# A change to a kernel

A Trainium2 kernel in Tile for eight cores. Each change is traced through the code before it is run; then its result is given, and at the end why.

## The inputs

From the reference program:

~~~python
D_MODEL = 1024
BATCH = 1
SEQ = 1024
DEPTH = 2
GRID_W = 64
CTX_LEN = 256
EPS = 1e-6
ROPE_BASE = 10000.0
Q_BLOCK = 128
MLA_HEADS = 8
MLA_NOPE = 64
MLA_ROPE = 32
MLA_V = 64
Q_LORA = 256
KV_LORA = 128
MLA_WIDTH = MLA_HEADS * MLA_V
LRU_HEADS = 4
LRU_WIDTH = 256
LRU_BLOCK = LRU_WIDTH // LRU_HEADS
CONV_W = 4
LRU_C = 8.0
SGU_GROUPS = 4
SGU_WIDTH = 256
SGU_GROUP_DIM = SGU_WIDTH // SGU_GROUPS
CHUNK = 128
MIX_WIDTH = MLA_WIDTH + LRU_WIDTH + SGU_WIDTH
IN_SIZES = (Q_LORA, KV_LORA, MLA_ROPE, LRU_WIDTH, LRU_WIDTH, SGU_WIDTH, SGU_WIDTH)
IN_WIDTH = sum(IN_SIZES)
IN_SPLITS = tuple(int(s) for s in np.cumsum(IN_SIZES)[:-1])
D_FF_RAW = -(-8 * D_MODEL // 3)
D_FF = (D_FF_RAW + 255) // 256 * 256
kernel_name = 'hybrid_mla_rglru_sgu_dit_block'
F32 = jnp.float32
~~~

The reference program's inputs, by name, type and shape, before any split over the cores:

~~~text
x: bfloat16 [1, 1024, 1024]
c: bfloat16 [1, 1024]
ctx: bfloat16 [1, 256, 1024]
c_ctx: bfloat16 [1024]
norm1: bfloat16 [2, 1024]
norm2: bfloat16 [2, 1024]
w_ada: bfloat16 [2, 1024, 6144]
b_ada: bfloat16 [2, 6144]
w_in: bfloat16 [2, 1024, 1440]
q_a_norm: bfloat16 [2, 256]
w_q_b: bfloat16 [2, 256, 768]
kv_a_norm: bfloat16 [2, 128]
w_kv_b: bfloat16 [2, 128, 1024]
conv_w: bfloat16 [2, 4, 256]
conv_b: bfloat16 [2, 256]
lru_w_r: bfloat16 [2, 2, 4, 64, 64]
lru_b_r: bfloat16 [2, 2, 256]
lru_w_i: bfloat16 [2, 2, 4, 64, 64]
lru_b_i: bfloat16 [2, 2, 256]
lru_lam: bfloat16 [2, 2, 256]
sgu_norm: bfloat16 [2, 256]
sgu_w: bfloat16 [2, 4, 128, 128]
sgu_b: bfloat16 [2, 4, 128]
out_norm: bfloat16 [2, 1024]
w_out: bfloat16 [2, 1024, 1024]
w_ffn_in: bfloat16 [2, 1024, 5632]
w_ffn_out: bfloat16 [2, 2816, 1024]
final_norm: bfloat16 [1024]
~~~

## The kernel

This version passes the check below. Parts that the changes do not touch are left out, as marked.

~~~python
import numpy as np
import concourse.bass as bass
from concourse import mybir
F32 = mybir.dt.float32
BF = mybir.dt.bfloat16
HF = mybir.dt.float16
AF = mybir.ActivationFunctionType
OP = mybir.AluOpType
AX = mybir.AxisListType
CORES = ("core_a", "core_b", "hbm")
EPS = 1e-6
NC_ = 32
NX = 128
T = NC_ + NX
CONVW = 163
def input_shard_spec():
    return {
        "x": (None, CORES, None),
        "w_ada": (None, None, CORES),
        "b_ada": (None, CORES),
    }
def _rope_tables():
    half = 16
    t = np.arange(1024)
    row = (t // 64).astype(np.float32)
    col = (t % 64).astype(np.float32)
    freq = (10000.0 ** (-np.arange(0, half, 2, dtype=np.float32) / half)).astype(np.float32)
    ar = row[:, None] * freq
    ac = col[:, None] * freq
    ang = np.concatenate([ar, ar, ac, ac], axis=-1).astype(np.float32)
    return np.ascontiguousarray(np.stack([np.cos(ang).T, np.sin(ang).T], axis=1)).astype(np.float32)
def kernel(tc, ins, outs):
# ... lines 33 to 35 left out
    pid = nc.partition_id()
    rope_d = nc.inline_tensor(_rope_tables(), name="rope_tab")
    id_d = nc.inline_tensor(np.eye(128, dtype=np.float32), name="ident_tab")
# ... lines 39 to 42 left out
    const = pool("const")
    wts = pool("wts")
    chunks = pool("chunks", 14)
    act = pool("act")
    rot = pool("rot", 2)
    rot3 = pool("rot3", 3)
    ps = es.enter_context(tc.psum_pool(name="ps", bufs=4))
    ps2 = es.enter_context(tc.psum_pool(name="ps2", bufs=2))
    ident_f = const.tile([128, 128], F32, name="ident_f")
    nc.scalar.dma_start(out=ident_f[:], in_=id_d[:, :])
    vec0 = const.tile([28, 128], BF, name="vec0")
    nc.scalar.dma_start(out=vec0[0:8, :], in_=ins["c"][:, :].rearrange("o (n p) -> (o n) p", p=128))
    nc.scalar.dma_start(out=vec0[8:16, :], in_=ins["c_ctx"][:].rearrange("(n p) -> n p", p=128))
    bada = const.tile([1, 2, 768], BF, name="bada")
    xin = act.tile([128, 1024], BF, name="xin", tag="att")
    nc.sync.dma_start(out=xin[:], in_=ins["x"][0, :, :])
    cin = act.tile([32, 1024], BF, name="cin", tag="attc")
    nc.sync.dma_start(out=cin[:], in_=ins["ctx"][0, bass.ds(pid * 32, 32), :])
    nc.scalar.dma_start(out=bada[:], in_=ins["b_ada"][:, :].rearrange("(o l) f -> o l f", o=1))
    wada = []
    for l in range(2):
        wa = []
        for q in range(3):
            ch = chunks.tile([128, 8, 256], BF, name="fin_t", tag="fin")
            nc.sync.dma_start(out=ch[:], in_=ins["w_ada"][l, :, 256 * q:256 * (q + 1)].rearrange("(k p) f -> p k f", p=128))
            wa.append(ch)
        wada.append(wa)
        if l == 0:
            cch = act.tile([128, 1024], BF, name="cch", tag="asq")
            nc.sync.dma_start(out=cch[:], in_=ins["ctx"][0, bass.ds((pid // 4) * 128, 128), :])
    vecs = const.tile([110, 128], BF, name="vecs")
    col = {}
    r = 0
    for name, n in (("norm1", 8), ("norm2", 8), ("out_norm", 8), ("q_a_norm", 2), ("kv_a_norm", 1),
                    ("conv_w", 8), ("conv_b", 2), ("lru_b_r", 4), ("lru_b_i", 4), ("lru_lam", 4), ("sgu_norm", 2)):
        ap = ins[name]
        if len(ap.shape) == 3:
            src = ap[:, :, :].rearrange("l a (n p) -> (l a n) p", p=128)
        else:
            src = ap[:, :].rearrange("l (n p) -> (l n) p", p=128)
        nc.scalar.dma_start(out=vecs[r:r + 2 * n, :], in_=src)
        for l in range(2):
            col[name, l] = r + l * n
        r += 2 * n
    nc.scalar.dma_start(out=vecs[r:r + 8, :], in_=ins["final_norm"][:].rearrange("(n p) -> n p", p=128))
    col["final_norm", 0] = r
    ropet = const.tile([96, 2, T], F32, name="ropet")
    nc.scalar.dma_start(out=ropet[64:96, :, NC_:], in_=rope_d[:, :, bass.ds(pid * 128, 128)])
    nc.vector.memset(ropet[64:96, 0:1, 0:NC_], 1.0)
    nc.vector.memset(ropet[64:96, 1:2, 0:NC_], 0.0)
    def load_weights(l):
        w = {}
        w["in"] = {}
        for c0, c1 in ((256, 416), (416, 672), (0, 256), (672, 928), (928, 1184), (1184, 1440)):
            ch = chunks.tile([128, 8, c1 - c0], BF, name="win_t", tag="fin")
            nc.sync.dma_start(out=ch[:], in_=ins["w_in"][l, :, c0:c1].rearrange("(k p) f -> p k f", p=128))
            for c in range(c0, c1, 32):
                w["in"][c] = (ch, c - c0)
        w["q"] = wts.tile([128, 2, 768], BF, name="w_q_t", tag="w_q")
        nc.sync.dma_start(out=w["q"][:], in_=ins["w_q_b"][l, :, :].rearrange("(k p) f -> p k f", p=128))
        w["kv"] = wts.tile([128, 1024], BF, name="w_kv_t", tag="w_kv")
        nc.sync.dma_start(out=w["kv"][:], in_=ins["w_kv_b"][l, :, :])
        w["sg"] = wts.tile([128, 4, 128], BF, name="w_sg_t", tag="w_sg")
        nc.sync.dma_start(out=w["sg"][:], in_=ins["sgu_w"][l, :, :, :].rearrange("g p q -> p g q"))
        bd = wts.tile([128, 2, 2, 2, 128], BF, name="bd_t", tag="bd")
        nc.gpsimd.memset(bd[:], 0.0)
        for gi, nm in enumerate(("lru_w_r", "lru_w_i")):
            for hf in range(2):
                for d in range(2):
                    nc.sync.dma_start(
                        out=bd[64 * hf:64 * hf + 64, gi, d, :, 64 * hf:64 * hf + 64],
                        in_=ins[nm][l, d, :, :, :].rearrange("(t f) i j -> f i t j", f=2)[hf],
                    )
        w["bd"] = bd
        bsb = wts.tile([128, 2, 128], BF, name="bsb_t", tag="bsb")
        for g in range(4):
            nc.sync.dma_start(
                out=bsb[64 * (g % 2):64 * (g % 2) + 64, g // 2, :],
                in_=ins["sgu_b"][l, g:g + 1, :].to_broadcast([64, 128]),
            )
        w["bsb"] = bsb
        w["out"] = []
        for j in (3, 2, 0, 1):
            ch = chunks.tile([128, 2, 1024], BF, name="wo_t", tag="fin")
            nc.sync.dma_start(out=ch[:], in_=ins["w_out"][l, 256 * j:256 * (j + 1), :].rearrange("(k p) f -> p k f", p=128))
            w["out"].append((j, ch))
        w["out"] = dict(w["out"])
        w["fin"] = []
        for j in range(11):
            pair = []
            for hlf in range(2):
                ch = chunks.tile([128, 8, 256], BF, name="fin_t", tag="fin")
                nc.sync.dma_start(
                    out=ch[:],
                    in_=ins["w_ffn_in"][l, :, 2816 * hlf + 256 * j:2816 * hlf + 256 * (j + 1)].rearrange("(k p) f -> p k f", p=128),
                )
                pair.append(ch)
            w["fin"].append(pair)
        w["fout"] = []
        for j in range(11):
            fo = chunks.tile([128, 2, 1024], BF, name="fout_t", tag="fin")
            nc.sync.dma_start(out=fo[:], in_=ins["w_ffn_out"][l, 256 * j:256 * (j + 1), :].rearrange("(k p) f -> p k f", p=128))
            w["fout"].append(fo)
        return w
    ident_b = const.tile([128, 128], BF, name="ident_b")
    nc.vector.tensor_copy(ident_b[:], ident_f[:])
    ident_h = const.tile([128, 128], HF, name="ident_h")
    nc.vector.tensor_copy(ident_h[:], ident_f[:])
    epst = const.tile([128, 1], F32, name="epst")
    nc.vector.memset(epst[:], EPS)
    set_a = lambda: nc.scalar.preload_act_table_set("natural_log_exp_and_others")
    two = const.tile([128, 1], F32, name="two")
    nc.vector.memset(two[:], 2.0)
    mhalf = const.tile([128, 4], F32, name="mhalf")
    nc.vector.memset(mhalf[:], -0.5)
    ones = {}
    for dim in (1024, 512, 256, 128):
        o = const.tile([128, 128], BF, name=f"ones{dim}")
        nc.gpsimd.memset(o[:], 1.0 / dim)
        ones[dim] = o
    cps = ps.tile([128, 16], BF, name="cps", tag="mm")
    nc.tensor.transpose(cps[:], vec0[0:16, :], ident_b[0:16, 0:16])
    csil = const.tile([128, 8, 2], HF, name="csil")
    nc.scalar.activation(csil[:].rearrange("p k w -> p w k"), cps[:].rearrange("p (w k) -> p w k", w=2), AF.Silu)
    one2 = const.tile([1, 2], HF, name="one2")
    nc.vector.memset(one2[:], 1.0)
    colv = const.tile([128, 110], F32, name="colv")
    vps = ps.tile([128, 110], BF, name="vps", tag="mm")
    nc.tensor.transpose(vps[:], vecs[:], ident_b[0:110, 0:110])
    nc.vector.tensor_copy(colv[:], vps[:])
    def C(name, l, i=0):
        k = col[name, l] + i
        return colv[:, k:k + 1]
    mods = []
    def modulation(l):
        mine = act.tile([2, 768], HF, name="ada_mine", tag="ptc")
        every = act.tile([2, 8, 768], HF, name="ada_every", tag="ga")
        for f in range(3):
            aps = ps.tile([2, 256], F32, name="aps", tag="mm")
            for k in range(8):
                nc.tensor.matmul(aps[:], csil[:, k, :], wada[l][f][:, k, :], start=(k == 0), stop=False)
            nc.tensor.matmul(aps[:], one2[:], bada[:, l, 256 * f:256 * (f + 1)], start=False, stop=True)
            nc.vector.tensor_copy(mine[:, 256 * f:256 * (f + 1)], aps[:])
        with tc.collective(replica_groups=groups, shared_outs=[every[:]], sems=1) as cc:
            (recv,) = cc.sems
            inc = cc.remote_dma_broadcast_einops(every[:], mine[:], remote_sem=recv, repeat="R p f -> S p R f")
            cc.wait_inc(recv, inc, acquire=[every[:]])
        mps = ps.tile([128, 48, 2], HF, name="mps", tag="mm")
        ev = every[:].rearrange("p r (a b) -> p (r a) b", b=128)
        for t in range(48):
            nc.tensor.transpose(mps[:, t, :], ev[:, t, :], ident_h[0:2, 0:2])
        mod = const.tile([128, 2, 6, 8], F32, name=f"mod{l}")
        nc.vector.tensor_copy(mod[:].rearrange("p w m t -> p (m t) w"), mps[:])
        ab = const.tile([128, 2, 2, 8], F32, name=f"ab{l}")
        for ni, (nm, kind) in enumerate((("norm1", 1), ("norm2", 4))):
            g = colv[:, col[nm, l]:col[nm, l] + 8]
            for w_ in range(2):
                nc.vector.scalar_tensor_tensor(ab[:, ni, w_, :], mod[:, w_, kind, :], 1.0, g, OP.add, OP.mult)
        return mod, ab
    lam = const.tile([128, 2, 4], F32, name="lam")
    for l in range(2):
        nc.vector.tensor_copy(lam[:, l, :], colv[:, col["lru_lam", l]:col["lru_lam", l] + 4])
    set_a()
    lama = const.tile([128, 2, 4], F32, name="lama")
    nc.scalar.activation(lama[:], lam[:], AF.Abs)
    lame = const.tile([128, 2, 4], F32, name="lame")
    nc.scalar.activation(lame[:], lama[:], AF.Exp, scale=-1.0)
    laml = const.tile([128, 2, 4], F32, name="laml")
    nc.scalar.activation(laml[:], lame[:], AF.Ln, bias=1.0)
    sp4 = const.tile([128, 2, 4], F32, name="sp4")
    nc.vector.tensor_scalar(sp4[:], lam[:], -1.0, 0.0, OP.mult, OP.max)
    nc.vector.tensor_tensor(sp4[:], sp4[:], laml[:], OP.add)
    nc.vector.tensor_scalar(sp4[:], sp4[:], 4.0, None, OP.mult)
    sp4n = const.tile([128, 2, 4], F32, name="sp4n")
    nc.vector.tensor_scalar(sp4n[:], sp4[:], -1.0, None, OP.mult)
    hb = const.tile([128, 2, 2, 4], F32, name="hb")
    for l in range(2):
        for gi, nm in enumerate(("lru_b_r", "lru_b_i")):
            nc.vector.tensor_scalar(hb[:, l, gi, :], colv[:, col[nm, l]:col[nm, l] + 4], 0.5, None, OP.mult)
    xT = const.tile([128, 8, T], F32, name="xT")
    xps = ps.tile([128, 8, 128], BF, name="xps", tag="mm")
    for k in range(8):
        nc.tensor.transpose(xps[:, k, :], xin[:, 128 * k:128 * (k + 1)], ident_b[:])
    nc.vector.tensor_copy(xT[:, :, NC_:], xps[:])
    xps2 = ps.tile([128, 8, 32], BF, name="xps2", tag="mm")
    for k in range(8):
        nc.tensor.transpose(xps2[:, k, :], cin[:, 128 * k:128 * (k + 1)], ident_b[0:32, 0:32])
    nc.vector.tensor_copy(xT[:, :, 0:NC_], xps2[:])
    def rstd_of(sq, ntile, dim, n, name):
        m = ps.tile([128, n], F32, name="ms_ps", tag="mm")
        for k in range(ntile):
            nc.tensor.matmul(m[:], ones[dim][:], sq[:, k, :], start=(k == 0), stop=(k == ntile - 1))
        rs = rot.tile([128, n], F32, name="rs_t", tag=f"rs{n}")
        nc.scalar.activation(rs[:], m[:], AF.Ln, bias=epst[:, 0:1])
        nc.scalar.activation(rs[:], rs[:], AF.Exp, scale=-0.5)
        return rs
    def norm_mod(src, n, ni, l, segs, dst, tg, xn=None):
        sq = act.tile([128, 8, n], BF, name="sq_t", tag="sqm")
        nc.scalar.activation(sq[:, 0:4, :], src[:, 0:4, :], AF.Square)
        nc.vector.tensor_tensor(sq[:, 4:8, :], src[:, 4:8, :], src[:, 4:8, :], OP.mult)
        rs = rstd_of(sq, 8, 1024, n, "n")
        if xn is None:
            xn = act.tile([128, 8, n], HF, name="xn_t", tag=f"xn{tg}")
        mod, ab = mods[l]
        for hlf in range(2):
            s = slice(4 * hlf, 4 * hlf + 4)
            nc.vector.tensor_tensor(xn[:, s, :], src[:, s, :], rs[:].unsqueeze(1).to_broadcast([128, 4, n]), OP.mult)
            for k in range(4 * hlf, 4 * hlf + 4):
                for c0, c1, w_ in segs:
                    a = ab[:, ni, w_, k:k + 1]
                    b = mod[:, w_, 3 * ni, k:k + 1]
                    if c1 - c0 >= 128:
                        nc.vector.tensor_scalar(dst[:, k, c0:c1], xn[:, k, c0:c1], a, b, OP.mult, OP.add)
                    else:
                        nc.scalar.activation(dst[:, k, c0:c1], xn[:, k, c0:c1], AF.Identity, bias=b, scale=a)
    KT = const.tile([97, 8, 1280], HF, name="KT", tag="KT")
    nc.gpsimd.memset(KT[96:97, :, :], 1.0)
    V = const.tile([128, 10, 8, 65], HF, name="V")
    nc.gpsimd.memset(V[:, :, :, 64:65], 1.0)
    halo = const.tile([128, 10, 12], HF, name="halo")
    nc.gpsimd.memset(halo[:], 0.0)
    SA = const.tile([128, 4, 17], F32, name="SA")
    nc.gpsimd.memset(SA[:], 0.0)
    SB = const.tile([128, 4, 17], F32, name="SB")
    nc.gpsimd.memset(SB[:], 0.0)
    SCALE = 1.0 / float(np.sqrt(96.0))
    def layer(l, w):
        last = l == 1
        mod, ab = mods[l]
        win = w["in"]
        Q0 = NC_ if last else 0
        NQ = T - Q0
        wkr = wts.tile([128, 8, 32], BF, name="wkr", tag="wkr")
        wch, wo_ = win[384]
        src = wch[:, :, wo_:wo_ + 32].rearrange("p k (b s e) -> p k b s e", b=2, s=2)
# ... lines 278 to 281 left out
        wqr = wts.tile([128, 2, 8, 32], BF, name="wqr", tag="wqr")
# ... lines 283 to 288 left out
        w["k"] = wts.tile([128, 512], BF, name="w_k_t", tag="w_k")
        nc.gpsimd.tensor_copy(w["k"][:].rearrange("p (h c) -> p h c", c=64), w["kv"][:].rearrange("p (h c) -> p h c", c=128)[:, :, 0:64])
        wsT = wts.tile([128, 4, 128], BF, name="wsT", tag="wsT")
        wps = ps.tile([128, 4, 128], BF, name="wps", tag="mm")
# ... lines 293 to 297 left out
        hT = act.tile([128, 8, T], HF, name="hT", tag="hT")
        norm_mod(xT, T, 0, l, ((NC_, T, 0), (0, NC_, 1)), hT, "m")
        def proj(c0, m, n0=0, tag="mm", pp=None, po=0):
            p = (pp or ps).tile([128, T - n0], F32, name="proj_ps", tag=tag)
            wt, off = win[c0]
            for k in range(8):
                nc.tensor.matmul(p[po:po + m, :], wt[:, k, off:off + m], hT[:, k, n0:], start=(k == 0), stop=(k == 7))
            return p
        snd = act.tile([128, T + 12], HF, name="snd", tag="snd")
        skr = act.tile([96, T], HF, name="skr", tag="skr")
        gath = act.tile([128, 8, T + 12], HF, name="gath", tag="gath")
        gkr = act.tile([96, 8, T], HF, name="gkr", tag="gkr")
        kvp = proj(256, 128)
        kva = act.tile([128, T], F32, name="kva", tag="kva")
        nc.vector.tensor_copy(kva[:], kvp[:])
        sqk = act.tile([128, 1, T], BF, name="sqk", tag="sqk")
        nc.scalar.activation(sqk[:, 0, :], kvp[:], AF.Square)
        krp = ps.tile([96, 2, T], F32, name="krp", tag="mm")
        for i_, wt in enumerate((wch[:, :, wo_:wo_ + 32], wkr[:])):
            for k in range(8):
                nc.tensor.matmul(krp[64:96, i_, :], wt[:, k, :], hT[:, k, :], start=(k == 0), stop=(k == 7))
        kt1 = act.tile([96, 2, T], F32, name="kt1", tag="kt1")
        nc.vector.tensor_tensor(kt1[64:96, :, :], krp[64:96, :, :], ropet[64:96, :, :], OP.mult)
        nc.vector.tensor_tensor(skr[64:96, :], kt1[64:96, 0, :], kt1[64:96, 1, :], OP.add)
        rsk = rstd_of(sqk, 1, 128, T, "k")
        nc.vector.scalar_tensor_tensor(snd[:, 0:T], kva[:], C("kv_a_norm", l), rsk[:], OP.mult, OP.mult)
        xe = act.tile([128, 2, 166], F32, name="xe", tag="xe")
# ... lines 325 to 332 left out
        with tc.collective(replica_groups=groups, shared_outs=[gath[:], gkr[:]], sems=1) as cc:
            (recv,) = cc.sems
            inc = cc.remote_dma_broadcast_einops(gkr[64:96, :, :], skr[64:96, :], remote_sem=recv, repeat="R p f -> S p R f")
            inc += cc.remote_dma_broadcast_einops(gath[:], snd[:], remote_sem=recv, repeat="R p f -> S p R f")
            cc.wait_inc(recv, inc, acquire=[gath[:], gkr[:]])
        qa = act.tile([128, 2, T], F32, name="qa", tag="qa")
        sqq = act.tile([128, 2, T], BF, name="sqq", tag="sqq")
# ... lines 340 to 344 left out
        qan = act.tile([128, 2, T], HF, name="qan", tag="qan")
        for t in range(2):
            nc.vector.scalar_tensor_tensor(qan[:, t, :], qa[:, t, :], C("q_a_norm", l, t), rsq[:], OP.mult, OP.mult)
        qT = act.tile([97, 8, T], HF, name="qT", tag="qT")
        for h0, nh in ((0, 3), (3, 3), (6, 2)):
            qp = ps.tile([96, nh, T], F32, name="qps", tag="mm")
            rp = ps.tile([96, nh, T], F32, name="rps", tag="mm")
# ... lines 352 to 360 left out
            t1 = rot.tile([96, 3, T], F32, name="qt1", tag="qt1", bufs=1)
            t2 = rot.tile([96, 3, T], F32, name="qt2", tag="qt2", bufs=1)
            cosb = ropet[64:96, 0:1, :].to_broadcast([32, nh, T])
            sinb = ropet[64:96, 1:2, :].to_broadcast([32, nh, T])
            nc.vector.tensor_tensor(t1[64:96, 0:nh, :], qp[64:96, :, :], cosb, OP.mult)
            nc.vector.tensor_tensor(t2[64:96, 0:nh, :], rp[64:96, :, :], sinb, OP.mult)
            nc.vector.tensor_tensor(qT[64:96, h0:h0 + nh, :], t1[64:96, 0:nh, :], t2[64:96, 0:nh, :], OP.add)
        if not last:
            cc3 = act.tile([128, 3, 8, 128], HF, name="cc3", tag="ga")
            ccT = cc3[:, 0, :, :]
            cps_ = ps.tile([128, 8, 128], BF, name="cc_ps", tag="mm")
            for k in range(8):
                nc.tensor.transpose(cps_[:, k, :], cch[:, 128 * k:128 * (k + 1)], ident_b[:])
            nc.vector.tensor_copy(ccT, cps_[:])
            hcc = cc3[:, 1, :, :]
            norm_mod(ccT, 128, 0, l, ((0, 128, 1),), hcc, "c", cc3[:, 2, :, :])
        gr = act.tile([128, 2, NQ], F32, name="gr", tag="gr")
        su = act.tile([128, 2, NQ], F32, name="su", tag="su")
        def spatial_in(h_ap):
            p = ps.tile([128, 256], F32, name="sv_ps", tag="mm")
            for k in range(8):
                nc.tensor.matmul(p[:], h_ap(k), win[1184][0][:, k, :], start=(k == 0), stop=(k == 7))
            gv = rot.tile([128, 4, 64], F32, name="gv", tag="gv")
            nc.scalar.activation(gv[:].rearrange("p g c -> p (g c)"), p[:], AF.Gelu_apprx_tanh)
            gq = rot.tile([128, 4, 64], F32, name="gq", tag="gq")
            nc.vector.tensor_tensor(gq[:], gv[:], gv[:], OP.mult)
            gs = rot.tile([128, 4], F32, name="gs", tag="gs")
# ... lines 388 to 390 left out
            vg = rot.tile([128, 4, 64], HF, name="vg", tag="vg")
# ... lines 392 to 397 left out
        sp = act.tile([128, 2, NQ], F32, name="sp", tag="sp")
        parts = [(vgx, wsT[:], w["bsb"][:], NC_ - Q0, 128)]
        if not last:
            vgc = spatial_in(lambda k: hcc[:, k, :])
            wsc = act.tile([128, 4, 32], BF, name="wsc", tag="wsc")
            nc.vector.tensor_copy(wsc[:], wsT[:, :, bass.ds((pid % 4) * 32, 32)])
            bsc = act.tile([128, 2, 32], BF, name="bsc", tag="bsc")
            nc.vector.tensor_copy(bsc[:], w["bsb"][:, :, bass.ds((pid % 4) * 32, 32)])
            parts.append((vgc, wsc[:], bsc[:], 0, 32))
        for vg, ws, bs, c0, n in parts:
            for t in range(2):
                p = ps.tile([128, n], F32, name="sgu_ps", tag="mm")
# ... lines 410 to 412 left out
                tmp = rot.tile([128, 128], F32, name="sgt", tag="sgt")
                nc.vector.scalar_tensor_tensor(tmp[:, 0:n], p[:], C("sgu_norm", l, t), bs[:, t, :], OP.mult, OP.add)
                nc.vector.tensor_tensor(sp[:, t, c0:c0 + n], tmp[:, 0:n], su[:, t, c0:c0 + n], OP.mult)
        yT = act.tile([128, 8, NQ], HF, name="yT", tag="yT")
        def merge2(src, row, name):
            s2 = act.tile([128, 2, NQ], BF, name="m2sq", tag="m2sq" + name)
            nc.vector.tensor_tensor(s2[:], src[:], src[:], OP.mult)
            rs = rstd_of(s2, 2, 256, NQ, name)
            for t in range(2):
                nc.vector.scalar_tensor_tensor(yT[:, row + t, :], src[:, t, :], C("out_norm", l, row + t), rs[:], OP.mult, OP.mult)
# ... lines 423 to 429 left out
        xc = act.tile([128, 2, CONVW], HF, name="xc", tag="xc")
        for t in range(2):
            acc = rot.tile([128, CONVW], F32, name="cacc", tag="cacc")
            nc.vector.tensor_scalar(acc[:], xe[:, t, 0:CONVW], C("conv_w", l, t), C("conv_b", l, t), OP.mult, OP.add)
            for k in range(1, 4):
                o = xc[:, t, :] if k == 3 else acc[:]
                nc.vector.scalar_tensor_tensor(o, xe[:, t, k:k + CONVW], C("conv_w", l, 2 * k + t), acc[:], OP.mult, OP.add)
        tri = act.tile([128, 2, 4, CONVW], F32, name="tri", tag="tri")
        aT = act.tile([128, 4, CONVW], F32, name="aT", tag="aT")
        bT = act.tile([128, 4, CONVW], F32, name="bT", tag="bT")
        tnh = act.tile([128, 4, CONVW], F32, name="tnh", tag="tnh")
        for d in range(2):
            for t in range(2):
                p = ps.tile([128, 2, CONVW], F32, name="gate_ps", tag="mm")
# ... lines 444 to 453 left out
        l2 = act.tile([128, 4, CONVW], F32, name="l2", tag="hl")
# ... lines 455 to 467 left out
        SEG = ((0, NC_), (35, CONVW))
        summ = act.tile([128, 2, 2, 4], F32, name="summ", tag="summ")
        lsum = act.tile([128, 2, 4], F32, name="lsum", tag="lsum")
        for s, (c0, c1) in enumerate(SEG):
            nc.vector.tensor_reduce(lsum[:, s, :], tri[:, 0, :, c0:c1], AX.X, OP.add)
            nc.vector.scalar_tensor_tensor(lsum[:, s, :], lsum[:, s, :], float(c1 - c0), sp4n[:, l, :], OP.add, OP.mult)
        nc.scalar.activation(summ[:, 0, :, :], lsum[:], AF.Exp)
        def scan(dt, s, o, init):
            c0, c1 = SEG[s]
            a_, b_ = aT[:, dt, c0:c1], bT[:, dt, c0:c1]
            if dt >= 2:
                a_, b_, o = a_[:, ::-1], b_[:, ::-1], o[:, ::-1]
            nc.vector.tensor_tensor_scan(o, a_, b_, init, OP.mult, OP.add)
        hl = act.tile([128, 4, CONVW], F32, name="hl", tag="hl")
# ... lines 482 to 484 left out
        for s, (c0, c1) in enumerate(SEG):
            nc.vector.tensor_copy(summ[:, 1, s, 0:2], hl[:, 0:2, c1 - 1:c1].rearrange("p a b -> p (a b)"))
            nc.vector.tensor_copy(summ[:, 1, s, 2:4], hl[:, 2:4, c0:c0 + 1].rearrange("p a b -> p (a b)"))
        stp = ps.tile([16, 128], F32, name="stp", tag="mm")
        nc.tensor.transpose(stp[:], summ[:].rearrange("p a s d -> p (a s d)"), ident_f[:])
        ssnd = act.tile([16, 128], F32, name="ssnd", tag="ssnd")
        nc.vector.tensor_copy(ssnd[:], stp[:])
        sall = act.tile([16, 8, 128], F32, name="sall", tag="tri")
        with tc.collective(replica_groups=groups, shared_outs=[sall[:]], sems=1) as cc:
            (recv,) = cc.sems
            inc = cc.remote_dma_broadcast_einops(sall[:], ssnd[:], remote_sem=recv, repeat="R p f -> S p R f")
            cc.wait_inc(recv, inc, acquire=[sall[:]])
        gps = ps.tile([128, 8, 2, 2, 4], F32, name="gps", tag="mm")
        for r_ in range(8):
# ... lines 499 to 505 left out
        pre = act.tile([128, 4, 17], F32, name="pre", tag="pre")
        nc.vector.tensor_tensor_scan(pre[:].rearrange("p a b -> p (a b)"), SA[:].rearrange("p a b -> p (a b)"),
                                     SB[:].rearrange("p a b -> p (a b)"), 0.0, OP.mult, OP.add)
        car = act.tile([128, 4, 2], F32, name="car", tag="car")
# ... lines 510 to 512 left out
        hh = act.tile([128, 4, NQ], F32, name="hh", tag="tnh")
# ... lines 514 to 517 left out
        rec = act.tile([128, 2, NQ], F32, name="rec", tag="hl")
# ... lines 519 to 526 left out
        lctx = act.tile([128, 8, NC_], HF, name="lctx", tag="lctx")
        nc.gpsimd.tensor_copy(lctx[:], gath[:, :, 0:NC_])
        lcf = lctx[:].rearrange("p r c -> p (r c)")
        for i_ in range(4):
            for c0, n, src in ((0, 256, lcf), (256, 512, gath[:, 0:4, NC_:T]), (768, 512, gath[:, 4:8, NC_:T])):
                p = ps.tile([128, n], F32, name="kp", tag="mm")
# ... lines 533 to 535 left out
        for kt in range(10):
            src = lcf[:, 128 * kt:128 * kt + 128] if kt < 2 else gath[:, kt - 2, NC_:T]
            p = ps.tile([128, 512], F32, name="vp", tag="mm")
# ... lines 539 to 542 left out
        mxp = act.tile([128, 8, 3], F32, name="mxp", tag="mxp")
        mx = act.tile([128, 8], HF, name="mx", tag="mx")
        for h in range(8):
            for ci, (c0, n) in enumerate(((0, 512), (512, 512), (1024, 256))):
                p = ps.tile([128, n], F32, name="sc", tag="mm")
# ... lines 548 to 550 left out
        for hq in range(2):
            mrow = ps.tile([97, 4, 128], F32, name="mrow", tag="mm")
# ... lines 553 to 556 left out
        if not last:
            mxc = act.tile([128, 2], HF, name="mxc", tag="mxc")
            for i_ in range(2):
                p = ps.tile([128, 256], F32, name="scc", tag="mm")
# ... lines 561 to 563 left out
            mcr = ps.tile([97, 8, 32], F32, name="mcr", tag="mm")
# ... lines 565 to 568 left out
        att = act.tile([128, 8, 64], F32, name="att", tag="att")
        den = act.tile([128, 8], F32, name="den", tag="den")
        def finish(o, n, q, at_, dn_):
            nc.vector.reciprocal(dn_[0:n, 4 * q:4 * q + 4], o[0:n, :, 64:65].rearrange("p h o -> p (h o)"))
            nc.vector.tensor_tensor(at_[0:n, 4 * q:4 * q + 4, :], o[0:n, :, 0:64],
                                    dn_[0:n, 4 * q:4 * q + 4].unsqueeze(2).to_broadcast([n, 4, 64]), OP.mult)
        for hq in range(2):
            o = ps2.tile([128, 4, 65], F32, name="pv_ps", tag="pv")
            for hh_ in range(4):
                h = 4 * hq + hh_
                pt = rot.tile([128, 10, 128], BF, name="pt", tag="pt")
                for k0, kn in ((0, 4), (4, 4), (8, 2)):
                    p = ps2.tile([128, 4, 128], F32, name="st", tag="st")
# ... lines 582 to 589 left out
        if not last:
            attc = act.tile([32, 8, 64], F32, name="attc", tag="attc")
            denc = act.tile([32, 8], F32, name="denc", tag="denc")
            ptc = act.tile([128, 8, 2, 32], BF, name="ptc", tag="ptc")
            p = ps2.tile([128, 8, 2, 32], F32, name="stc", tag="st")
# ... lines 595 to 598 left out
            for hq in range(2):
                o = ps2.tile([32, 4, 65], F32, name="pvc", tag="pv")
# ... lines 601 to 606 left out
        for at_, n, c0 in todo:
            af = at_[:].rearrange("p h c -> p (h c)")
            sq = act.tile([128, 512], F32, name="asq", tag="asq")
            asum = rot.tile([128, 1], F32, name="asum", tag="asum")
# ... lines 611 to 613 left out
            an = rot.tile([128, 512], HF, name="an", tag="an")
            nc.vector.tensor_scalar(an[0:n, :], af, asum[0:n, :], None, OP.mult)
            tp = ps.tile([128, 4, n], HF, name="atp", tag="mm")
            for k in range(4):
                nc.tensor.transpose(tp[:, k, :], an[0:n, 128 * k:128 * k + 128], ident_h[0:n, 0:n])
            for k in range(4):
                nc.vector.tensor_scalar(yT[:, k, c0:c0 + n], tp[:, k, :], C("out_norm", l, k), None, OP.mult)
        segs = [(NC_, T, 0)] + ([] if last else [(0, NC_, 1)])
        korder = (6, 7, 4, 5, 0, 1, 2, 3)
        for m in range(8):
            p = ps.tile([128, NQ], F32, name="wo_ps", tag="mm")
            for i_, k in enumerate(korder):
                nc.tensor.matmul(p[:], w["out"][k // 2][:, k % 2, 128 * m:128 * m + 128], yT[:, k, :], start=(i_ == 0), stop=(i_ == 7))
            for c0, c1, w_ in segs:
                nc.vector.scalar_tensor_tensor(xT[:, m, c0:c1], p[:, c0 - Q0:c1 - Q0], mod[:, w_, 2, m:m + 1], xT[:, m, c0:c1], OP.mult, OP.add)
        h2 = act.tile([128, 8, NQ], HF, name="h2", tag="hT")
        norm_mod(xT[:, :, Q0:], NQ, 1, l, [(a - Q0, b - Q0, w_) for a, b, w_ in segs], h2, "m")
        ga = act.tile([128, 22, NQ], BF, name="ga", tag="ga")
        for j in range(22):
            p = ps.tile([128, 2, NQ], F32, name="ff_ps", tag="mm")
            for u in range(2):
                ch = w["fin"][j // 2][u]
                for k in range(8):
                    nc.tensor.matmul(p[:, u, :], ch[:, k, 128 * (j % 2):128 * (j % 2) + 128], h2[:, k, :], start=(k == 0), stop=(k == 7))
            sg = rot.tile([128, NQ], F32, name="sg", tag="sg")
            nc.scalar.activation(sg[:], p[:, 0, :], AF.Silu)
            nc.vector.tensor_tensor(ga[:, j, :], sg[:], p[:, 1, :], OP.mult)
        for m in range(8):
            p = ps.tile([128, NQ], F32, name="fo_ps", tag="mm")
            for j in range(22):
                nc.tensor.matmul(p[:], w["fout"][j // 2][:, j % 2, 128 * m:128 * m + 128], ga[:, j, :], start=(j == 0), stop=(j == 21))
            for c0, c1, w_ in segs:
                nc.vector.scalar_tensor_tensor(xT[:, m, c0:c1], p[:, c0 - Q0:c1 - Q0], mod[:, w_, 5, m:m + 1], xT[:, m, c0:c1], OP.mult, OP.add)
    mods.append(modulation(0))
    w0 = load_weights(0)
    mods.append(modulation(1))
    layer(0, w0)
    layer(1, load_weights(1))
    set_a()
    xf = xT[:, :, NC_:]
    sq = act.tile([128, 8, 128], BF, name="fsq", tag="sqm")
# ... lines 655 to 657 left out
    fin = act.tile([128, 8, 128], BF, name="fin_o", tag="xnm")
    for k in range(8):
        nc.vector.scalar_tensor_tensor(fin[:, k, :], xf[:, k, :], C("final_norm", 0, k), rs[:], OP.mult, OP.mult)
    fps = ps.tile([128, 8, 128], BF, name="fps", tag="mm")
    for k in range(8):
        nc.tensor.transpose(fps[:, k, :], fin[:, k, :], ident_b[:])
    omine = act.tile([128, 1024], BF, name="omine", tag="att")
    nc.vector.tensor_copy(omine[:], fps[:].rearrange("p k c -> p (k c)"))
    oall = const.tile([128, 8, 1024], BF, name="oall", tag="KT")
    with tc.collective(replica_groups=groups, shared_outs=[oall[:]], sems=1) as cc:
        (recv,) = cc.sems
        inc = cc.remote_dma_broadcast_einops(oall[:], omine[:], remote_sem=recv, repeat="R p f -> S p R f")
        cc.wait_inc(recv, inc, acquire=[oall[:]])
    nc.sync.dma_start(out=out[0, :, :].rearrange("(r p) f -> p r f", r=8), in_=oall[:])
    es.close()
~~~

## The check

Each version is built for the chip and then run in the instruction-level simulator with its race detector on. The run must end, and the outputs must be finite and agree with the reference within bounds. A version can fail by a data race, a semaphore race, a deadlock, NaN or inf, wrong values, a read of memory that it has not written, or a refusal by the build. The simulator fills memory that was never written with NaN and refuses most reads of bytes that still belong to an earlier tile. Tile gives a tile its slot at its first write; tiles of one tag take their slots in the order in which the code first writes them, while other ready work may be reordered; a deadlock over slots is found when the kernel is built.

## Change 1, to the kernel above

~~~diff
--- before.py
+++ after.py
@@ -1,6 +1,7 @@
 import numpy as np
 import concourse.bass as bass
 from concourse import mybir
+SYNC = mybir.DependencyInfo(mybir.DependencyClass.Sync, mybir.DependencyReason.DATA)
 F32 = mybir.dt.float32
 BF = mybir.dt.bfloat16
 HF = mybir.dt.float16
@@ -48,60 +49,73 @@
     rot3 = pool("rot3", 3)
     ps = es.enter_context(tc.psum_pool(name="ps", bufs=4))
     ps2 = es.enter_context(tc.psum_pool(name="ps2", bufs=2))
+    bulk_hist = []
+    def bulk(out, in_, after=None):
+        d = nc.sync.dma_start(out=out, in_=in_)
+        if len(bulk_hist) >= 3:
+            tc.add_manual_dep(d.ins, bulk_hist[-3].ins.name, SYNC, reason="few loads in flight")
+        if after is not None:
+            tc.add_manual_dep(d.ins, after.ins.name, SYNC, reason="message first")
+        bulk_hist.append(d)
+        return d
+    vec0 = const.tile([32, 128], BF, name="vec0")
+    nc.scalar.dma_start(out=vec0[0:8, :], in_=ins["c"][:, :].rearrange("o (n p) -> (o n) p", p=128))
+    nc.sync.dma_start(out=vec0[8:16, :], in_=ins["c_ctx"][:].rearrange("(n p) -> n p", p=128))
     ident_f = const.tile([128, 128], F32, name="ident_f")
-    nc.scalar.dma_start(out=ident_f[:], in_=id_d[:, :])
-    vec0 = const.tile([28, 128], BF, name="vec0")
-    nc.scalar.dma_start(out=vec0[0:8, :], in_=ins["c"][:, :].rearrange("o (n p) -> (o n) p", p=128))
-    nc.scalar.dma_start(out=vec0[8:16, :], in_=ins["c_ctx"][:].rearrange("(n p) -> n p", p=128))
-    bada = const.tile([1, 2, 768], BF, name="bada")
-    xin = act.tile([128, 1024], BF, name="xin", tag="att")
-    nc.sync.dma_start(out=xin[:], in_=ins["x"][0, :, :])
-    cin = act.tile([32, 1024], BF, name="cin", tag="attc")
-    nc.sync.dma_start(out=cin[:], in_=ins["ctx"][0, bass.ds(pid * 32, 32), :])
-    nc.scalar.dma_start(out=bada[:], in_=ins["b_ada"][:, :].rearrange("(o l) f -> o l f", o=1))
-    wada = []
-    for l in range(2):
+    nc.gpsimd.dma_start(out=ident_f[:], in_=id_d[:, :])
+    def load_ada(l):
         wa = []
         for q in range(3):
             ch = chunks.tile([128, 8, 256], BF, name="fin_t", tag="fin")
-            nc.sync.dma_start(out=ch[:], in_=ins["w_ada"][l, :, 256 * q:256 * (q + 1)].rearrange("(k p) f -> p k f", p=128))
+            bulk(ch[:], ins["w_ada"][l, :, 256 * q:256 * (q + 1)].rearrange("(k p) f -> p k f", p=128))
             wa.append(ch)
-        wada.append(wa)
-        if l == 0:
-            cch = act.tile([128, 1024], BF, name="cch", tag="asq")
-            nc.sync.dma_start(out=cch[:], in_=ins["ctx"][0, bass.ds((pid // 4) * 128, 128), :])
-    vecs = const.tile([110, 128], BF, name="vecs")
+        return wa
+    xin = act.tile([128, 1024], BF, name="xin", tag="att")
+    nc.scalar.dma_start(out=xin[:], in_=ins["x"][0, :, :])
+    wada = [load_ada(0)]
+    nc.scalar.dma_start(out=vec0[16:32, :], in_=ins["norm1"][:, :].rearrange("l (n p) -> (l n) p", p=128))
+    bada = const.tile([1, 2, 768], BF, name="bada")
+    nc.scalar.dma_start(out=bada[:], in_=ins["b_ada"][:, :].rearrange("(o l) f -> o l f", o=1))
+    cin = act.tile([32, 1024], BF, name="cin", tag="attc")
+    nc.sync.dma_start(out=cin[:], in_=ins["ctx"][0, bass.ds(pid * 32, 32), :])
+    cch = act.tile([128, 1024], BF, name="cch", tag="asq")
+    vecs = const.tile([94, 128], BF, name="vecs")
     col = {}
     r = 0
-    for name, n in (("norm1", 8), ("norm2", 8), ("out_norm", 8), ("q_a_norm", 2), ("kv_a_norm", 1),
-                    ("conv_w", 8), ("conv_b", 2), ("lru_b_r", 4), ("lru_b_i", 4), ("lru_lam", 4), ("sgu_norm", 2)):
+    for name, n in (("kv_a_norm", 1), ("q_a_norm", 2), ("conv_w", 8), ("conv_b", 2), ("lru_b_r", 4), ("lru_b_i", 4),
+                    ("lru_lam", 4), ("sgu_norm", 2), ("norm2", 8), ("out_norm", 8)):
         ap = ins[name]
         if len(ap.shape) == 3:
             src = ap[:, :, :].rearrange("l a (n p) -> (l a n) p", p=128)
         else:
             src = ap[:, :].rearrange("l (n p) -> (l n) p", p=128)
-        nc.scalar.dma_start(out=vecs[r:r + 2 * n, :], in_=src)
+        nc.gpsimd.dma_start(out=vecs[r:r + 2 * n, :], in_=src)
         for l in range(2):
             col[name, l] = r + l * n
         r += 2 * n
-    nc.scalar.dma_start(out=vecs[r:r + 8, :], in_=ins["final_norm"][:].rearrange("(n p) -> n p", p=128))
+    nc.gpsimd.dma_start(out=vecs[r:r + 8, :], in_=ins["final_norm"][:].rearrange("(n p) -> n p", p=128))
     col["final_norm", 0] = r
+    col["norm1", 0], col["norm1", 1] = 94 + 16, 94 + 24
     ropet = const.tile([96, 2, T], F32, name="ropet")
-    nc.scalar.dma_start(out=ropet[64:96, :, NC_:], in_=rope_d[:, :, bass.ds(pid * 128, 128)])
-    nc.vector.memset(ropet[64:96, 0:1, 0:NC_], 1.0)
-    nc.vector.memset(ropet[64:96, 1:2, 0:NC_], 0.0)
-    def load_weights(l):
+    nc.vector.memset(ropet[:], 0.0)
+    for p0 in (0, 64):
+        nc.gpsimd.dma_start(out=ropet[p0:p0 + 32, :, NC_:], in_=rope_d[:, :, bass.ds(pid * 128, 128)])
+        nc.vector.memset(ropet[p0:p0 + 32, 0:1, 0:NC_], 1.0)
+    def load_weights(l, after=None):
         w = {}
         w["in"] = {}
-        for c0, c1 in ((256, 416), (416, 672), (0, 256), (672, 928), (928, 1184), (1184, 1440)):
+        for n_, (c0, c1) in enumerate(((256, 416), (416, 672), (0, 256), (1184, 1440), (672, 928), (928, 1184))):
             ch = chunks.tile([128, 8, c1 - c0], BF, name="win_t", tag="fin")
-            nc.sync.dma_start(out=ch[:], in_=ins["w_in"][l, :, c0:c1].rearrange("(k p) f -> p k f", p=128))
+            bulk(ch[:], ins["w_in"][l, :, c0:c1].rearrange("(k p) f -> p k f", p=128), after if n_ >= 2 else None)
             for c in range(c0, c1, 32):
                 w["in"][c] = (ch, c - c0)
-        w["q"] = wts.tile([128, 2, 768], BF, name="w_q_t", tag="w_q")
-        nc.sync.dma_start(out=w["q"][:], in_=ins["w_q_b"][l, :, :].rearrange("(k p) f -> p k f", p=128))
-        w["kv"] = wts.tile([128, 1024], BF, name="w_kv_t", tag="w_kv")
-        nc.sync.dma_start(out=w["kv"][:], in_=ins["w_kv_b"][l, :, :])
+            if n_ == 2:
+                w["q"] = wts.tile([128, 2, 768], BF, name="w_q_t", tag="w_q")
+                bulk(w["q"][:], ins["w_q_b"][l, :, :].rearrange("(k p) f -> p k f", p=128))
+                w["kv"] = wts.tile([128, 1024], BF, name="w_kv_t", tag="w_kv")
+                bulk(w["kv"][:], ins["w_kv_b"][l, :, :])
+        if l == 0:
+            bulk(cch[:], ins["ctx"][0, bass.ds((pid // 4) * 128, 128), :])
         w["sg"] = wts.tile([128, 4, 128], BF, name="w_sg_t", tag="w_sg")
         nc.sync.dma_start(out=w["sg"][:], in_=ins["sgu_w"][l, :, :, :].rearrange("g p q -> p g q"))
         bd = wts.tile([128, 2, 2, 2, 128], BF, name="bd_t", tag="bd")
@@ -122,27 +136,28 @@
             )
         w["bsb"] = bsb
         w["out"] = []
-        for j in (3, 2, 0, 1):
-            ch = chunks.tile([128, 2, 1024], BF, name="wo_t", tag="fin")
-            nc.sync.dma_start(out=ch[:], in_=ins["w_out"][l, 256 * j:256 * (j + 1), :].rearrange("(k p) f -> p k f", p=128))
-            w["out"].append((j, ch))
-        w["out"] = dict(w["out"])
+        for j in range(4):
+            ch = chunks.tile([128, 8, 256], BF, name="wo_t", tag="fin")
+            bulk(ch[:], ins["w_out"][l, :, 256 * j:256 * (j + 1)].rearrange("(k p) f -> p k f", p=128))
+            w["out"].append(ch)
+        if l == 0:
+            wada.append(load_ada(1))
         w["fin"] = []
         for j in range(11):
             pair = []
             for hlf in range(2):
                 ch = chunks.tile([128, 8, 256], BF, name="fin_t", tag="fin")
-                nc.sync.dma_start(
-                    out=ch[:],
-                    in_=ins["w_ffn_in"][l, :, 2816 * hlf + 256 * j:2816 * hlf + 256 * (j + 1)].rearrange("(k p) f -> p k f", p=128),
-                )
+                bulk(ch[:], ins["w_ffn_in"][l, :, 2816 * hlf + 256 * j:2816 * hlf + 256 * (j + 1)].rearrange("(k p) f -> p k f", p=128))
                 pair.append(ch)
             w["fin"].append(pair)
         w["fout"] = []
-        for j in range(11):
-            fo = chunks.tile([128, 2, 1024], BF, name="fout_t", tag="fin")
-            nc.sync.dma_start(out=fo[:], in_=ins["w_ffn_out"][l, 256 * j:256 * (j + 1), :].rearrange("(k p) f -> p k f", p=128))
-            w["fout"].append(fo)
+        for j in range(4):
+            parts = []
+            for k0, k1 in ((0, 8), (8, 16), (16, 22)):
+                fo = chunks.tile([128, k1 - k0, 256], BF, name="fout_t", tag="fin")
+                bulk(fo[:], ins["w_ffn_out"][l, 128 * k0:128 * k1, 256 * j:256 * (j + 1)].rearrange("(k p) f -> p k f", p=128))
+                parts += [fo[:, k, :] for k in range(k1 - k0)]
+            w["fout"].append(parts)
         return w
     ident_b = const.tile([128, 128], BF, name="ident_b")
     nc.vector.tensor_copy(ident_b[:], ident_f[:])
@@ -160,65 +175,76 @@
         o = const.tile([128, 128], BF, name=f"ones{dim}")
         nc.gpsimd.memset(o[:], 1.0 / dim)
         ones[dim] = o
-    cps = ps.tile([128, 16], BF, name="cps", tag="mm")
-    nc.tensor.transpose(cps[:], vec0[0:16, :], ident_b[0:16, 0:16])
+    cps = ps.tile([128, 32], BF, name="cps", tag="mm")
+    nc.tensor.transpose(cps[:], vec0[:], ident_b[0:32, 0:32])
     csil = const.tile([128, 8, 2], HF, name="csil")
-    nc.scalar.activation(csil[:].rearrange("p k w -> p w k"), cps[:].rearrange("p (w k) -> p w k", w=2), AF.Silu)
+    nc.scalar.activation(csil[:].rearrange("p k w -> p w k"), cps[:, 0:16].rearrange("p (w k) -> p w k", w=2), AF.Silu)
     one2 = const.tile([1, 2], HF, name="one2")
     nc.vector.memset(one2[:], 1.0)
-    colv = const.tile([128, 110], F32, name="colv")
-    vps = ps.tile([128, 110], BF, name="vps", tag="mm")
-    nc.tensor.transpose(vps[:], vecs[:], ident_b[0:110, 0:110])
-    nc.vector.tensor_copy(colv[:], vps[:])
+    colv = const.tile([128, 126], F32, name="colv")
+    nc.vector.tensor_copy(colv[:, 94:126], cps[:])
     def C(name, l, i=0):
         k = col[name, l] + i
         return colv[:, k:k + 1]
     mods = []
     def modulation(l):
-        mine = act.tile([2, 768], HF, name="ada_mine", tag="ptc")
-        every = act.tile([2, 8, 768], HF, name="ada_every", tag="ga")
+        mine = act.tile([2, 768], HF, name="ada_mine", tag="ada_mine")
         for f in range(3):
             aps = ps.tile([2, 256], F32, name="aps", tag="mm")
             for k in range(8):
                 nc.tensor.matmul(aps[:], csil[:, k, :], wada[l][f][:, k, :], start=(k == 0), stop=False)
             nc.tensor.matmul(aps[:], one2[:], bada[:, l, 256 * f:256 * (f + 1)], start=False, stop=True)
             nc.vector.tensor_copy(mine[:, 256 * f:256 * (f + 1)], aps[:])
+        mps = ps.tile([128, 6, 2], HF, name="mps", tag="mm")
+        for t in range(6):
+            nc.tensor.transpose(mps[:, t, :], mine[:, 128 * t:128 * (t + 1)], ident_h[0:2, 0:2])
+        msnd = act.tile([128, 6, 2], HF, name="msnd", tag="msnd")
+        nc.vector.tensor_copy(msnd[:], mps[:])
+        every = act.tile([128, 8, 6, 2], HF, name="ada_every", tag="ada_every")
         with tc.collective(replica_groups=groups, shared_outs=[every[:]], sems=1) as cc:
             (recv,) = cc.sems
-            inc = cc.remote_dma_broadcast_einops(every[:], mine[:], remote_sem=recv, repeat="R p f -> S p R f")
+            inc = cc.remote_dma_broadcast_einops(every[:].rearrange("p r a b -> p r (a b)"), msnd[:].rearrange("p a b -> p (a b)"),
+                                                 remote_sem=recv, repeat="R p f -> S p R f")
+            trig = cc.last_trigger
             cc.wait_inc(recv, inc, acquire=[every[:]])
-        mps = ps.tile([128, 48, 2], HF, name="mps", tag="mm")
-        ev = every[:].rearrange("p r (a b) -> p (r a) b", b=128)
-        for t in range(48):
-            nc.tensor.transpose(mps[:, t, :], ev[:, t, :], ident_h[0:2, 0:2])
+        return every, trig
+    def modulation_end(l, every):
         mod = const.tile([128, 2, 6, 8], F32, name=f"mod{l}")
-        nc.vector.tensor_copy(mod[:].rearrange("p w m t -> p (m t) w"), mps[:])
+        nc.vector.tensor_copy(mod[:].rearrange("p w m t -> p (m t) w"), every[:].rearrange("p r a w -> p (r a) w"))
         ab = const.tile([128, 2, 2, 8], F32, name=f"ab{l}")
-        for ni, (nm, kind) in enumerate((("norm1", 1), ("norm2", 4))):
-            g = colv[:, col[nm, l]:col[nm, l] + 8]
-            for w_ in range(2):
-                nc.vector.scalar_tensor_tensor(ab[:, ni, w_, :], mod[:, w_, kind, :], 1.0, g, OP.add, OP.mult)
-        return mod, ab
+        mods.append((mod, ab))
+        gain(l, 0)
+    def gain(l, ni):
+        mod, ab = mods[l]
+        nm, kind = (("norm1", 1), ("norm2", 4))[ni]
+        g = colv[:, col[nm, l]:col[nm, l] + 8]
+        for w_ in range(2):
+            nc.vector.scalar_tensor_tensor(ab[:, ni, w_, :], mod[:, w_, kind, :], 1.0, g, OP.add, OP.mult)
     lam = const.tile([128, 2, 4], F32, name="lam")
-    for l in range(2):
-        nc.vector.tensor_copy(lam[:, l, :], colv[:, col["lru_lam", l]:col["lru_lam", l] + 4])
-    set_a()
     lama = const.tile([128, 2, 4], F32, name="lama")
-    nc.scalar.activation(lama[:], lam[:], AF.Abs)
     lame = const.tile([128, 2, 4], F32, name="lame")
-    nc.scalar.activation(lame[:], lama[:], AF.Exp, scale=-1.0)
     laml = const.tile([128, 2, 4], F32, name="laml")
-    nc.scalar.activation(laml[:], lame[:], AF.Ln, bias=1.0)
     sp4 = const.tile([128, 2, 4], F32, name="sp4")
-    nc.vector.tensor_scalar(sp4[:], lam[:], -1.0, 0.0, OP.mult, OP.max)
-    nc.vector.tensor_tensor(sp4[:], sp4[:], laml[:], OP.add)
-    nc.vector.tensor_scalar(sp4[:], sp4[:], 4.0, None, OP.mult)
     sp4n = const.tile([128, 2, 4], F32, name="sp4n")
-    nc.vector.tensor_scalar(sp4n[:], sp4[:], -1.0, None, OP.mult)
     hb = const.tile([128, 2, 2, 4], F32, name="hb")
-    for l in range(2):
-        for gi, nm in enumerate(("lru_b_r", "lru_b_i")):
-            nc.vector.tensor_scalar(hb[:, l, gi, :], colv[:, col[nm, l]:col[nm, l] + 4], 0.5, None, OP.mult)
+    def late_vectors():
+        vps = ps.tile([128, 94], BF, name="vps", tag="mm")
+        nc.tensor.transpose(vps[:], vecs[:], ident_b[0:94, 0:94])
+        nc.vector.tensor_copy(colv[:, 0:94], vps[:])
+        gain(0, 1)
+    def lru_constants():
+        for l in range(2):
+            nc.vector.tensor_copy(lam[:, l, :], colv[:, col["lru_lam", l]:col["lru_lam", l] + 4])
+        nc.scalar.activation(lama[:], lam[:], AF.Abs)
+        nc.scalar.activation(lame[:], lama[:], AF.Exp, scale=-1.0)
+        nc.scalar.activation(laml[:], lame[:], AF.Ln, bias=1.0)
+        nc.vector.tensor_scalar(sp4[:], lam[:], -1.0, 0.0, OP.mult, OP.max)
+        nc.vector.tensor_tensor(sp4[:], sp4[:], laml[:], OP.add)
+        nc.vector.tensor_scalar(sp4[:], sp4[:], 4.0, None, OP.mult)
+        nc.vector.tensor_scalar(sp4n[:], sp4[:], -1.0, None, OP.mult)
+        for l in range(2):
+            for gi, nm in enumerate(("lru_b_r", "lru_b_i")):
+                nc.vector.tensor_scalar(hb[:, l, gi, :], colv[:, col[nm, l]:col[nm, l] + 4], 0.5, None, OP.mult)
     xT = const.tile([128, 8, T], F32, name="xT")
     xps = ps.tile([128, 8, 128], BF, name="xps", tag="mm")
     for k in range(8):
@@ -256,7 +282,7 @@
                     else:
                         nc.scalar.activation(dst[:, k, c0:c1], xn[:, k, c0:c1], AF.Identity, bias=b, scale=a)
     KT = const.tile([97, 8, 1280], HF, name="KT", tag="KT")
-    nc.gpsimd.memset(KT[96:97, :, :], 1.0)
+    nc.vector.memset(KT[96:97, :, :], 1.0)
     V = const.tile([128, 10, 8, 65], HF, name="V")
     nc.gpsimd.memset(V[:, :, :, 64:65], 1.0)
     halo = const.tile([128, 10, 12], HF, name="halo")
@@ -307,6 +333,8 @@
         skr = act.tile([96, T], HF, name="skr", tag="skr")
         gath = act.tile([128, 8, T + 12], HF, name="gath", tag="gath")
         gkr = act.tile([96, 8, T], HF, name="gkr", tag="gkr")
+        if l == 0:
+            late_vectors()
         kvp = proj(256, 128)
         kva = act.tile([128, T], F32, name="kva", tag="kva")
         nc.vector.tensor_copy(kva[:], kvp[:])
@@ -365,6 +393,8 @@
             nc.vector.tensor_tensor(t1[64:96, 0:nh, :], qp[64:96, :, :], cosb, OP.mult)
             nc.vector.tensor_tensor(t2[64:96, 0:nh, :], rp[64:96, :, :], sinb, OP.mult)
             nc.vector.tensor_tensor(qT[64:96, h0:h0 + nh, :], t1[64:96, 0:nh, :], t2[64:96, 0:nh, :], OP.add)
+        if l == 0:
+            lru_constants()
         if not last:
             cc3 = act.tile([128, 3, 8, 128], HF, name="cc3", tag="ga")
             ccT = cc3[:, 0, :, :]
@@ -623,9 +653,11 @@
         for m in range(8):
             p = ps.tile([128, NQ], F32, name="wo_ps", tag="mm")
             for i_, k in enumerate(korder):
-                nc.tensor.matmul(p[:], w["out"][k // 2][:, k % 2, 128 * m:128 * m + 128], yT[:, k, :], start=(i_ == 0), stop=(i_ == 7))
+                nc.tensor.matmul(p[:], w["out"][m // 2][:, k, 128 * (m % 2):128 * (m % 2) + 128], yT[:, k, :], start=(i_ == 0), stop=(i_ == 7))
             for c0, c1, w_ in segs:
                 nc.vector.scalar_tensor_tensor(xT[:, m, c0:c1], p[:, c0 - Q0:c1 - Q0], mod[:, w_, 2, m:m + 1], xT[:, m, c0:c1], OP.mult, OP.add)
+        if l == 0:
+            every1, _ = modulation(1)
         h2 = act.tile([128, 8, NQ], HF, name="h2", tag="hT")
         norm_mod(xT[:, :, Q0:], NQ, 1, l, [(a - Q0, b - Q0, w_) for a, b, w_ in segs], h2, "m")
         ga = act.tile([128, 22, NQ], BF, name="ga", tag="ga")
@@ -638,15 +670,18 @@
             sg = rot.tile([128, NQ], F32, name="sg", tag="sg")
             nc.scalar.activation(sg[:], p[:, 0, :], AF.Silu)
             nc.vector.tensor_tensor(ga[:, j, :], sg[:], p[:, 1, :], OP.mult)
+        if l == 0:
+            modulation_end(1, every1)
+            gain(1, 1)
         for m in range(8):
             p = ps.tile([128, NQ], F32, name="fo_ps", tag="mm")
             for j in range(22):
-                nc.tensor.matmul(p[:], w["fout"][j // 2][:, j % 2, 128 * m:128 * m + 128], ga[:, j, :], start=(j == 0), stop=(j == 21))
+                nc.tensor.matmul(p[:], w["fout"][m // 2][j][:, 128 * (m % 2):128 * (m % 2) + 128], ga[:, j, :], start=(j == 0), stop=(j == 21))
             for c0, c1, w_ in segs:
                 nc.vector.scalar_tensor_tensor(xT[:, m, c0:c1], p[:, c0 - Q0:c1 - Q0], mod[:, w_, 5, m:m + 1], xT[:, m, c0:c1], OP.mult, OP.add)
-    mods.append(modulation(0))
-    w0 = load_weights(0)
-    mods.append(modulation(1))
+    every0, trig0 = modulation(0)
+    w0 = load_weights(0, trig0)
+    modulation_end(0, every0)
     layer(0, w0)
     layer(1, load_weights(1))
     set_a()
~~~

### Trace

1. The hunks, in order.
 - Header: new name `SYNC`.
 - Loads: `bulk` with manual edges; `vec0` [32,128]; `ident_f`, `vecs` (94 rows) and rope move to the gpsimd queue, `xin` to scalar; `load_ada`; `cch` only allocated; new `col` order; `ropet` zeroed whole, with two row blocks loaded.
 - `load_weights`: `win` order, `after`, and `cch` and `load_ada(1)` loaded here. `w["out"]` becomes 4 column tiles, `w["fout"]` 4×3 tiles, all tag "fin" (14 slots).
 - `cps` [128,32], `colv` [128,126]; `vps` moves into `late_vectors`.
 - `modulation`: transpose before sending; tags `ada_mine`, `msnd`, `ada_every`; split into `modulation_end` and `gain`.
 - `lam` to `hb` move into `lru_constants`; the early `set_a()` goes.
 - KT memset goes to the vector engine.
 - `layer`: four `if l == 0` insertions and new indices in the two output projections.
 - Tail: new order of modulation and loading.

2. Vector rows. `vecs` receives 2+4+16+4+8+8+8+4+16+16 = 86 rows, then `final_norm` at 86..93, giving 94. That agrees with `[94, 128]` and with `ident_b[0:94, 0:94]`. `vec0` rows 0:8, 8:16 and 16:32 have three DMAs, so all 32 rows are written before `transpose(cps[:], vec0[:], ...)`. `colv[:, 94:126]` takes all 32 columns; norm1 layer 0 is at 94+16 = 110 and layer 1 at 118, ending at 126. `csil` still reads columns 0:16 of `cps`.

3. `cps` is now read by ScalarE (`csil`) and VectorE (`colv[:, 94:126]`). Is that a bank conflict? The Trainium skill's PSUM page says two engines reading one bank and quadrant collide. Both reads are of one tile under Tile, whose tracker serializes any same-bank pair of two engines within a tensor. Closed by that tracker.

4. Is `colv[:, 0:94]` read before it exists? The order in the code is `modulation(0)`, `load_weights(0)`, `modulation_end(0, every0)`, `layer(0, w0)`. `modulation_end` calls `gain(0, 0)`, which reads 110:118, already written. In layer 0, the first `norm_mod` uses `ab[:, 0]` and `mod`, both written. `late_vectors()` then stands before `kvp = proj(256, 128)`, and the first printed `C(...)` in the layer is `kv_a_norm`, after it. `gain(0, 1)` fills `ab[:, 1]` from norm2 there, long before the `norm_mod` into `h2`. Lines 278 to 281, 283 to 288 and 293 to 297 precede it and are left out; nothing printed shows a vector read there.

5. `lru_constants()` comes after the query loop. The printed reader of `sp4n` is the `lsum` line, later; the gate lines that would read `hb` are left out, but they stand after `gate_ps`, also later. It runs once, and layer 1 reuses the const tiles. The removed `set_a()` only preloaded a table: the skill's ScalarE page says a compiler pass places a load before every activation that needs one.

6. Modulation layout. `mine` is [2,768]; six transposes write `mps[:, t, :]` with two fp16 elements at byte 4t, each an aligned whole word, which is the case where the skill's PSUM page says each element lands at its own address. Core r sends `msnd[p, a, w]`, and `every[p, r, a, w]` holds output channel 768r+128a+p, so block index is 6r+a. `mod` is viewed as `p (m t) w` with m·8+t over 48 blocks. First: r=0, a=0 gives 0; middle: r=4, a=0 gives 24, so m=3, t=0; last: r=7, a=5 gives 47, so m=5, t=7. The ordering matches the old `(r a)` order. The broadcast operands are [128,8,12] and [128,12], the same rank as `gath` and `snd`.

7. Reuse of `every` and `msnd`. `every1` takes the slot of `every0` after its only reader, the copy in `modulation_end(0)`, which precedes layer 0 in code. Peers' writes are inside a `tc.collective` naming `shared_outs=[every[:]]`, and the local read follows `wait_inc(..., acquire=[every[:]])`. The collectives are issued in one order on all cores: mod0, gath/gkr, sall, mod1, then layer 1's, then `oall`. No crossing appears.

8. Chunk slots. Sequence for layer 0: wada0 1–3, win 4–9, wo 10–13, wada1 14–16, fin 17–38, fout 39–50. Tiles 15 and 16 need two slots back, and the three of wada0 are freed by `modulation(0)`, which needs no later load. Tile 17 uses the third. Fin from 18 on needs win tiles, which are read before `wo_ps`. `modulation(1)` stands after the output projection and before h2, needing only tiles 14–16. The fin pairs are consumed in order; the 12 fout tiles fit in 14 slots and are read in order m//2 = 0..3. Layer 1 follows with 6, 4, 22 and 12 in the same order. No wait points forward.

9. Manual edges. The third edge of `bulk` is from load n to load n−3: load 0 to 2 none, load 3 waits on 0, always backward. From the third `win` load on, loads also wait on `trig0`. Does the trigger need anything behind that load on the sync queue? It needs `msnd`, hence `mine`, wada0, `bada` (scalar queue), `vec0` (scalar and sync, first lines) and `ident_f` (gpsimd queue). None of them follows it. Peers are in the same state. `cin` on sync was issued earlier. No cycle. `cc.last_trigger` and its `.ins` are builder names whose behaviour no printed line settles.

10. Projections. `w["out"][m // 2][:, k, 128 * (m % 2):...]`: m=0,k=6 takes rows 768.. and columns 0:128; m=5 takes tile 2, columns 128:256, i.e. 640:768; m=7 reaches 1024. `fout` parts per j number 8+8+6 = 22, and index j=21 is `fo[:, 5, :]` of rows 2048:2816. Both are in range, and the accumulation flags are unchanged.

11. `win` keys are still multiples of 32 from each c0, including 384 and 1184; only load order moved. `cch` is written by `bulk` in `load_weights(0)`, before its reader in layer 0 and before the later tile `asq` with the same tag.

12. `ropet`: the whole memset precedes the two DMAs and the 1.0 memsets, and overlaps are ordered by Tile. Rows 64:96 get cos and sin in NC_:, with 1.0 and 0.0 in 0:NC_; rows 0:32 have no printed reader. The gpsimd DMAs do no cast that differs from the former queue. The vector memset of KT at partition 96 is an SBUF write that VectorE may do.

13. Space. New tags cost 1536+192+24 bytes before padding, while "ga" falls from 12288 to 7040 and "ptc" from 1536 to 1024. `colv` grows 64 bytes. The total falls.

14. Weighing. No place gives a certain fault. The riskiest new access is the read of `colv` rows 0:94 inside layer 0, closed by `late_vectors()` standing before `kvp`; next is the load edge on `trig0`, closed by every source of the message being issued ahead of it. What remains is the builder's handling of that trigger edge. The forecast is a pass.

Verdict before the run: it passes the check (chance of passing: 80 in 100).

### Result

The version passed the check.

## Why change 1 passed

A near version read memory that it had not written, or went out of bounds:

~~~text
concourse.bass_interp.WorkerFailure: Worker process crashed during simulation: 1 (exit code 1), 2 (exit code 1), 3 (exit code 1), 4 (exit code 1), 5 (exit code 1), 6 (exit code 1), 7 (exit code 1), 8 (exit code 1)
Worker 1 raised RuntimeError: Attempt to read data for sbuf tensor colv_188 (id: 28) accessed memory that's uninitialized
(The other workers' errors are in this exception's `raised`, and on stderr.)
~~~

From that version to this one:

~~~diff
--- before.py
+++ after.py
@@ -334,4 +334,6 @@
         gath = act.tile([128, 8, T + 12], HF, name="gath", tag="gath")
         gkr = act.tile([96, 8, T], HF, name="gkr", tag="gkr")
+        if l == 0:
+            late_vectors()
         kvp = proj(256, 128)
         kva = act.tile([128, T], F32, name="kva", tag="kva")
@@ -393,5 +395,4 @@
             nc.vector.tensor_tensor(qT[64:96, h0:h0 + nh, :], t1[64:96, 0:nh, :], t2[64:96, 0:nh, :], OP.add)
         if l == 0:
-            late_vectors()
             lru_constants()
         if not last:
~~~

The likeliest place to break was `colv`. This change splits its single fill in two: `nc.vector.tensor_copy(colv[:, 94:126], cps[:])` early, and columns 0:94 only inside `late_vectors()`. For layer 0, `col` puts `kv_a_norm` at column 0 and `q_a_norm` at columns 2 and 3, so both are in the late part.

Inside the layer, the earlier `norm_mod` needs only `mod` and `ab[:, 0]`. `gain(0, 0)` builds the latter from columns 110:118, which are already written. Outside `late_vectors()` itself, the next printed use is `C("kv_a_norm", l)`, in the write of `snd[:, 0:T]`. `late_vectors()` stands before `kvp = proj(256, 128)`, so that read follows the write in program order and Tile can make it wait.

The near version called `late_vectors()` after the query loop. There the reads for `snd` and `qan` come first in the code, with no earlier writer to wait for. Its message says that data read from `colv_188` is "uninitialized". It names no instruction; the `kv_a_norm` read is likely the first.

The rule, that bytes must be written before they are read, comes from the check and the message. The code supplies the order.

On a chip. No chip run of this version is shown, and a pass in the simulator leaves that open.

The trace in hindsight. The forecast was right. Step 4 decided it by placing `late_vectors()` before the `kv_a_norm` read; the near version confirms that this was the real risk.

Step 9, "`vec0` (scalar and sync, first lines)": `vec0[16:32, :]` is loaded only after `load_ada(0)`, though still ahead of `load_weights`. The same step's "loads also wait on `trig0`" is too wide: only the last four `win` loads are given `after`, and `w["q"]`, `w["kv"]` and the later `bulk` loads have no direct edge to the trigger; the argument against a cycle stands. Step 14, "`colv` rows 0:94": they are columns, `colv[:, 0:94]`.

Step 7's slot reuse rests on the `act` pool's buffer count, which is left out. Steps 4, 5 and 12 pass over left-out lines. The pass settles, for the checker, step 9's doubt about `cc.last_trigger` and its edge.

To carry over. When one fill of a constant tile is split into an early and a late part, map each column index to its part and check that the late write stands in the code before the first read of any of its columns.
